# A change to a kernel

A Trainium2 kernel in raw Bass. Each change is traced through the code before it is run; then its result is given, and at the end why.

## The inputs

From the reference program:

~~~python
D_MODEL = 1024
BATCH = 1
SEQ = 1024
DEPTH = 1
DEC_BATCH = 1
DEC_SEQ = 256
PAST_LEN = 128
D_MIX = D_MODEL
HEAD_DIM = 64
D_ATTN = D_MIX // 2
N_HEADS = D_ATTN // HEAD_DIM
N_KV_HEADS = 2
Q_PER_KV = N_HEADS // N_KV_HEADS
D_KV = N_KV_HEADS * HEAD_DIM
D_CONV = D_MIX - D_ATTN
CONV_WIDTH = 31
CONV_PAD = CONV_WIDTH // 2
D_IN = D_ATTN + 2 * D_KV + 2 * D_CONV
N_EXPERTS = 16
CAPACITY_FACTOR = 2
D_EXPERT = D_MODEL
GRID_W = 64
ROPE_THETA = 10000.0
ROPE_AXIS_DIM = HEAD_DIM // 2
Q_BLOCK = 128
EPS = 1e-6
kernel_name = "hybrid_conformer_axialgqa_ec_moe_encoder"
_drawn_inputs = setup_inputs
def setup_inputs(seed: int = 0) -> dict:
    key = jax.random.key(seed)
    ks = jax.random.split(key, 24)
    f32 = jnp.float32
    nrm = lambda k, shape, sc: jax.random.normal(k, shape, f32) * sc
    D = D_MODEL
    return {
        "x_prompt": nrm(ks[0], (BATCH, SEQ, D), 1.0),
        "x_sample": nrm(ks[1], (DEC_BATCH, DEC_SEQ, D), 1.0),
        "c_prompt": nrm(ks[2], (BATCH, D), 1.0),
        "c_sample": nrm(ks[3], (DEC_BATCH, D), 1.0),
        "ada_w": nrm(ks[4], (DEPTH, D, 6 * D), 0.5 * D ** -0.5),
        "ada_b": nrm(ks[5], (DEPTH, 6 * D), 0.02),
        "norm_mix": 1.0 + nrm(ks[6], (DEPTH, D), 0.05),
        "w_in": nrm(ks[7], (DEPTH, D, D_IN), D ** -0.5),
        "q_norm": 1.0 + nrm(ks[8], (DEPTH, HEAD_DIM), 0.05),
        "k_norm": 1.0 + nrm(ks[9], (DEPTH, HEAD_DIM), 0.05),
        "conv_w": nrm(ks[10], (DEPTH, CONV_WIDTH, 1, D_CONV), CONV_WIDTH ** -0.5),
        "conv_b": nrm(ks[11], (DEPTH, D_CONV), 0.02),
        "conv_ln_g": 1.0 + nrm(ks[12], (DEPTH, D_CONV), 0.05),
        "conv_ln_b": nrm(ks[13], (DEPTH, D_CONV), 0.02),
        "w_out": nrm(ks[14], (DEPTH, D_MIX, D), D_MIX ** -0.5),
        "norm_ffn": 1.0 + nrm(ks[15], (DEPTH, D), 0.05),
        "w_router": nrm(ks[16], (DEPTH, D, N_EXPERTS), D ** -0.5),
        "w_gate": nrm(ks[17], (DEPTH, N_EXPERTS, D, D_EXPERT), D ** -0.5),
        "w_up": nrm(ks[18], (DEPTH, N_EXPERTS, D, D_EXPERT), D ** -0.5),
        "w_down": nrm(ks[19], (DEPTH, N_EXPERTS, D_EXPERT, D), D_EXPERT ** -0.5),
    }
def setup_inputs(seed=0):
    import zlib
    import numpy as np
    out = dict(_drawn_inputs(seed))
    spreads = {}
    factors = {'ada_b': 3.94,
     'norm_mix': 6.786,
     'q_norm': 8.0,
     'k_norm': 8.0,
     'conv_b': 8.0,
     'conv_ln_g': 7.046,
     'conv_ln_b': 8.0,
     'norm_ffn': 5.212}
    for name, (base, spread) in spreads.items():
        noise = np.random.default_rng([zlib.crc32(name.encode()), seed]).standard_normal(out[name].shape)
        drawn = base * np.exp(spread * noise) if base else spread * noise
        out[name] = __import__('jax').numpy.asarray(drawn.astype(out[name].dtype))
    for name, factor in factors.items():
        out[name] = (out[name] * factor).astype(out[name].dtype)
    return out
~~~

## The kernel

This version passes the check below. Parts that the changes do not touch are left out, as marked.

~~~python
from contextlib import ExitStack
import numpy as np
import concourse.bass as bass
from concourse import mybir
F32 = mybir.dt.float32
F32R = mybir.dt.float32r
U32 = mybir.dt.uint32
ACT = mybir.ActivationFunctionType
ALU = mybir.AluOpType
AX = mybir.AxisListType
P = 128
D = 1024
KC = D // P
# ... lines 14 to 17 left out
HD = 64
# ... lines 19 to 21 left out
DA = NH * HD
DKV = NKV * HD
DC = D - DA
CC = DC // P
TAPS = 31
PAD = TAPS // 2
D_IN = DA + 2 * DKV + 2 * DC
NQKV = DA + 2 * DKV
# ... lines 30 to 46 left out
ADA_BLOCK = 512
# ... lines 48 to 51 left out
def encoder_layer(nc, x_p, x_s, c_p, c_s, ada_w, ada_b, norm_mix, w_in, q_norm, k_norm, conv_w, conv_b,
                  ln_g, ln_b, w_out, norm_ffn, w_router, w_gate, w_up, w_down, rope_cos, rope_sin,
# ... lines 54 to 58 left out
    Z1 = small + 16384
    Z2 = Z1 + 81920
    Z3 = Z2 + 93184
    at = {"small": small}
    def put(name, shape, dt, offset):
        return nc.alloc_sbuf_tensor_at(name, shape, dt, offset=offset)
    def keep(name, shape, dt=F32):
# ... lines 66 to 68 left out
        assert at["small"] <= Z1
# ... lines 70 to 86 left out
    eps_col = keep("eps_col", [P, 1])
    g_top_p = keep("g_top_p", [P, NE])
    g_top_s = keep("g_top_s", [P, NE])
    i_top_p = keep("i_top_p", [P, NE], U32)
    i_top_s = keep("i_top_s", [P, NE], U32)
    i_row_s = keep("i_row_s", [P, NE], U32)
    i_now = keep("i_now", [P, 4], U32)
    strip_no = keep("strip_no", [P, 1])
    smx = keep("smx", [P, 3, NT])
    mod_rows = keep("mod_rows", [P, ADA_BLOCK])
    rope_c = put("rope_c", [P, 8, 2, HD], F32, at["small"])
    rope_s = put("rope_s", [P, 8, 2, HD], F32, at["small"] + 4096)
    gate1_row = put("gate1_row", [P, 2, D], F32, at["small"])
    assert at["small"] + 8192 <= Z1, at["small"] + 8192 - Z1
    x_in = put("x_in", [P, 2, D], F32, Z1)
    h_t = put("h_t", [P, 2, KC, 2 * P], F32, Z1 + 8192)
    w_in_sb = put("w_in_sb", [P, KC, D_IN], F32, Z1 + 24576)
    ada = [put(f"ada{k}", [P, 4 * ADA_BLOCK], F32, Z2 + 8192 * k if k < KC - 1 else Z1 + 8192) for k in range(KC)]
    rows = put("rows", [ROWS, P], F32, Z3)
    taps_row = put("taps_row", [TAPS, DC], F32, Z3 + 512)
    gains = put("gains", [P, 2, HD], F32, Z3 + 2560)
    ngains = put("ngains", [P, 2, HD], F32, Z3 + 3072)
    cos_sb = put("cos_sb", [P, 8, HD // 2], F32, Z1 + 16384)
    sin_sb = put("sin_sb", [P, 8, HD // 2], F32, Z1 + 17408)
    q_st = put("q_st", [P, NT, NH, P], F32R, Z2)
    k_hi = put("k_hi", [P, NKV, TOK], F32R, Z2 + 40960)
    k_lo = put("k_lo", [P, NKV, TOK], F32R, Z2 + 51200)
    v_one = put("v_one", [P, NT, NKV, HD + 1], F32, Z2 + 61440)
    a_t = put("a_t", [P, CC, A_ROW], F32, Z2 + 71680)
    junk = put("junk", [P, D], F32, Z3 + 4096)
    qk = [put(f"qk{i}", [P, 10, HD], F32, Z3 + 8192 + 2560 * i) for i in range(2)]
    sq = put("sq", [P, 10, HD], F32, Z3 + 13312)
    rot1 = sq
    rot2 = put("rot2", [P, 10, HD], F32, Z3 + 15872)
    sig = put("sig", [P, 2, 2 * P], F32, Z3 + 18432)
    ada2_at = [Z1, Z1 + 8192] + [Z1 + 32768 + 8192 * i for i in range(KC - 2)]
    ada2 = [put(f"ada2_{k}", [P, 4 * ADA_BLOCK], F32, ada2_at[k]) for k in range(KC)]
    diag = [put(f"diag{i}", [P, 2, 4, P], F32, o) for i, o in enumerate((Z1 + 28672, Z3 + 16384))]
    c_t = [put(f"c_t{i}", [P, CC, n], F32, Z3 + 8192 * i) for i, (_, n) in enumerate(SPANS)]
    w_out_sb = put("w_out_sb", [P, KC, D], F32, Z1)
    probs = put("probs", [P, 2, SP_TOK], F32, Z1 + 32768)
    probs_t = put("probs_t", [P, KC, QPK, P], F32, Z1 + 40960)
    mix_t = put("mix_t", [P, CC, TOK], F32, Z1 + 57344)
    q_now = put("q_now", [P, 2, P], F32R, Z1 + 77824)
    out_rows = put("out_rows", [P, QPK, HD], F32, Z1 + 78848)
    rsum = put("rsum", [P, QPK, 1], F32, Z1 + 79872)
    sq_c = [put(f"sq_c{i}", [P, CC, SPANS[i][1]], F32, o) for i, o in enumerate((Z1 + 16384, Z1 + 45056, Z2 + 88064))]
    rt_c = [put(f"rt_c{i}", [P, SPANS[i][1]], F32, o) for i, o in enumerate((Z1 + 24576, Z1 + 53248, Z2 + 92160))]
    rs_c = [put(f"rs_c{i}", [P, SPAN], F32, o) for i, o in enumerate((Z1 + 26624, Z1 + 55296))]
    x_again = put("x_again", [P, 2, D], F32, Z1 + 32768)
    x1 = put("x1", [P, 2, D], F32, Z1 + 40960)
    xn2 = put("xn2", [P, 2, D], F32, Z1 + 49152)
    h2_t = put("h2_t", [P, KC, 2 * P], F32, Z2 + 65536)
    w_hi = put("w_hi", [P, KC, D], F32R, Z2)
    w_lo = put("w_lo", [P, KC, D], F32R, Z1)
    s_hi = put("s_hi", [P, 2, KC, P], F32R, Z2 + 73728)
    mix_lo = put("mix_lo", [P, CC, TOK], F32R, Z1 + 57344)
    c_lo = [put(f"c_lo{i}", [P, CC, n], F32R, Z3 + 8192 * i) for i, (_, n) in enumerate(SPANS)]
# ... lines 145 to 151 left out
    aff_p = put("aff_p", [RANKED, HALF], F32, Z1 + 77824)
    flip = put("flip", [P, P], F32, Z3 + 20480)
# ... lines 154 to 165 left out
    raw = [put(f"raw{i}", [P, KC, D], F32, o) for i, o in enumerate((Z1, Z2, Z2 + 32768))]
    low = [put(f"low{i}", [P, KC, D], F32R, o) for i, o in enumerate((Z1, Z2, Z2 + 32768))]
    high_at = [Z1 + 57344 + 4096 * i for i in range(5)] + [Z1 + 32768 + 4096 * i for i in range(6)] + [Z1 + 77824]
    high = [put(f"high{i}", [P, D], F32R, o) for i, o in enumerate(high_at)]
    assert len(high) == RING
    xg_p = put("xg_p", [CAP_P, D], F32, Z3)
    xg_s = put("xg_s", [CAP_S, D], F32, Z3 + 4096)
    x_hi = put("x_hi", [P, KC, P], F32R, Z3 + 8192)
    x_full = put("x_full", [P, KC, P], F32, Z3 + 12288)
    x_lo = put("x_lo", [P, KC, P], F32R, Z3 + 12288)
    gate2_p = put("gate2_p", [P, D], F32, Z3 + 16384)
    hid = put("hid", [CAP_P, D], F32, Z2 + 65536)
    hid_hi = put("hid_hi", [P, KC, P], F32R, Z2 + 69632)
    hid_lo = put("hid_lo", [P, KC, P], F32R, Z2 + 73728)
    ye_p = put("ye_p", [CAP_P, D], F32, Z2 + 77824)
    diag2 = put("diag2", [P, 2 * KC, P], F32, Z2 + 73728)
    xs_t = put("xs_t", [P, KC, CAP_S], F32, Z2 + 81920)
    hs_t = put("hs_t", [P, KC, CAP_S], F32, Z2 + 82944)
    hid_s = put("hid_s", [2 * CAP_S, 2, D // 4], F32, Z2 + 83968)
    ye_s = put("ye_s", [P, D // 4], F32, Z2 + 86016)
    sil_s = put("sil_s", [P, 2, D // 4], F32, Z2 + 88064)
    gate2_s = put("gate2_s", [P, D // 4], F32, at["small"])
    with ExitStack() as ctx:
        two = [ctx.enter_context(nc.psum_tensor(f"banks{2 * i}", [P, 2, 512], F32)) for i in range(4)]
        def bank(k):
            return two[k // 2][:, k % 2, :]
        def sem(name):
            return ctx.enter_context(nc.semaphore(name))
        rows_loaded = sem("rows_loaded")
# ... lines 195 to 201 stand in the diff
        ident_made = sem("ident_made")
        fills_made = sem("fills_made")
        pad_made = sem("pad_made")
        cols_turned = sem("cols_turned")
        cols_ready = sem("cols_ready")
        silu_ready = sem("silu_ready")
        ada_used = sem("ada_used")
        rows_ready = sem("rows_ready")
        rows_copied = sem("rows_copied")
        rows_turned = sem("rows_turned")
        mod_ready = sem("mod_ready")
        scale_ready = sem("scale_ready")
        gains_scaled = sem("gains_scaled")
        tables_ready = sem("tables_ready")
        x_squared = sem("x_squared")
        x_root = sem("x_root")
        x_recip = sem("x_recip")
        x_normed = sem("x_normed")
# ... lines 220 to 370 left out
            return l + (s0 - 1), l + (t0 - 1), j
        MEAN_BANK = (0, 1, 3)
        VAR_BANK = (1, 1, 3)
        def tile_parts(t_mix, t_c, q):
            o = P * (q % (SPAN // P))
            return t_mix[:, :, P * q:P * (q + 1)], t_c[q // (SPAN // P)][:, :, o:o + P]
        block = ctx.enter_context(nc.Block())
        @block.sync
        def _(sp):
            for r, src, n in ((ROW_C, c_p[0], KC), (ROW_C + KC, c_s[0], KC), (ROW_NMIX, norm_mix[0], KC),
                              (ROW_NFFN, norm_ffn[0], KC), (ROW_CB, conv_b[0], CC), (ROW_LG, ln_g[0], CC),
                              (ROW_LB, ln_b[0], CC), (ROW_AB, ada_b[0], 6 * KC)):
                sp.dma_start(rows[r:r + n, :], src.rearrange("(k q) -> k q", q=P)).then_inc(rows_loaded, 16)
            sp.dma_start(taps_row[:, :], conv_w[0, :, 0, :]).then_inc(rows_loaded, 16)
            ada_view = ada_w[0].rearrange("(k q) n -> k q n", q=P)
            def ada_cols(s):
                c, n = ADA_SETS[s]
                return slice(P * c, P * c + ADA_BLOCK * n)
            for k in range(KC):
# ... lines 390 to 402 stand in the diff
                sp.wait_ge(t_ready[n % 2], n // 2 + 1)
                sp.dma_start(x_in[:, :, :], x_rows(p)).then_inc(x_loaded, 16)
            n = turn_at["x", NPAIR - 1] + 3
            sp.wait_ge(t_ready[n % 2], n // 2 + 1)
            sp.wait_ge(qkv_ready, 2 * NT - 4)
            for k in range(KC):
                if k == 2:
                    sp.wait_ge(qkv_ready, 2 * NT)
                sp.dma_start(ada2[k][:, :], ada_view[k, :, ada_cols(1)]).then_inc(ada_loaded[k // 2], 16)
            for k in range(KC):
                if k < KC - 1:
                    sp.wait_ge(ada_used, (KC - 1) + k + 1)
                else:
                    sp.wait_ge(rows_ready, 2)
                sp.dma_start(ada2[k][:, :], ada_view[k, :, ada_cols(2)]).then_inc(ada_loaded[k // 2], 16)
            sp.wait_ge(rows_ready, 3)
            sp.wait_ge(scaled, CC)
            sp.dma_start(w_out_sb[:, :, :], w_out[0].rearrange("(k q) n -> q k n", q=P)).then_inc(w_out_loaded, 16)
# ... lines 421 to 423 left out
            def load_gate_up(e, h, before=None):
                for i in range(KC // 2):
                    if before is not None:
                        sp.wait_ge(chunk_used, before + KC * h + 2 * i + 2)
                    pair = slice(2 * i, 2 * i + 2)
                    sp.dma_start(raw[h][:, pair, 0:D // 2], gate_view[e, h, :, pair, :]).then_inc(raw_loaded[2 * h + i // 2], 16)
                    sp.dma_start(raw[h][:, pair, D // 2:D], up_view[e, h, :, pair, :]).then_inc(raw_loaded[2 * h + i // 2], 16)
            def load_down(e, before=None):
                for i in range(KC // 2):
                    if before is not None:
                        sp.wait_ge(chunk_used, before + 2 * KC + 2 * i + 2)
                    pair = slice(2 * i, 2 * i + 2)
                    sp.dma_start(raw[2][:, pair, :], down_view[e, :, pair, :]).then_inc(raw_loaded[4 + i // 2], 16)
            for p in range(NPAIR):
                if p == 0:
                    sp.wait_ge(conv_out, 3 * CC)
                    sp.wait_ge(out_copied, STEPS + 1)
                else:
                    sp.wait_ge(x1_ready, 2 * p)
                sp.dma_start(x_again[:, :, :], x_rows(p)).then_inc(x_reloaded, 16)
                if p == NPAIR - 1:
                    sp.wait_ge(mix_ready, NT)
                    load_gate_up(0, 0)
                for a in range(2):
# ... lines 448 to 450 left out
                    sp.wait_ge(x1_ready, q + 1)
                    sp.dma_start(dst_y[P * a:P * (a + 1), :], x1[:, a, :]).then_inc(y_stored[a], 16)
                    sp.wait_ge(xn2_ready, q + 1)
                    sp.dma_start(dst_n[P * a:P * (a + 1), :], xn2[:, a, :]).then_inc(xn_stored[a], 16)
            load_gate_up(0, 1)
            load_down(0)
            with sp.Fori(1, NE) as e:
# ... lines 458 to 462 left out
        def _(pool):
# ... lines 464 to 483 left out
            pool.memset(v_one[:, :, :, HD:HD + 1], 1.0).then_inc(fills_made, 1)
            for q in range(NT):
# ... lines 486 to 489 left out
                pool.tensor_tensor(sq[:, :, :], qk[a][:, :, :], qk[a][:, :, :], ALU.mult).then_inc(sq_ready, 1)
# ... lines 491 to 493 left out
                tab = rope_s[:, q % 8, :, :].rearrange("p g (i b) -> p g i b", b=2)
                for b in range(2):
                    for g, h0, nh in ((0, 0, NH), (1, NH, NKV)):
                        t = tab[:, g:g + 1, :, b].to_broadcast([P, nh, HD // 2])
                        last = pool.tensor_tensor(out[:, h0:h0 + nh, :, b], even[:, h0:h0 + nh, :, 1 - b], t, ALU.mult)
# ... lines 499 to 531 left out
            for i in range(2 * KC):
                pool.tensor_scalar(diag2[:, i, :], ident[:, :], mod[:, GATE2 + i % KC, i // KC:i // KC + 1], None,
                                   ALU.mult).then_inc(diag2_made, 1)
# ... lines 535 to 560 left out
                                        compute_op=ALU.add).then_inc(scattered, 16)
                pool.wait_ge(y_p_ready, e + 2)
                pool.sem_inc(pool_steps, 1)
                pool.indirect_dma_start(y_p[0], bass.IndirectOffsetOnAxis(i_now[:, 2:3], axis=0), ye_p[:, :], None,
                                        compute_op=ALU.add).then_inc(scattered, 16)
                pool.wait_ge(scattered, 32 * e + 32)
                pool.sem_inc(ye_free, 1)
            with pool.Fori(0, NE - 1) as e:
                expert(e, True)
            expert(NE - 1, False)
        @block.scalar
        def _(act):
            act.wait_ge(cols_ready, 1)
            act.wait_ge(pad_made, 1)
            act.activation(silu_pad[:, :, 0:2], cols[:, ROW_C:ROW_C + 2 * KC].rearrange("p (g k) -> p k g", g=2),
                           ACT.Silu).then_inc(silu_ready, 1)
            def copy_rows(s):
                r = STRIP * ADA_SETS[s][1]
                act.wait_ge(rows_ready, s + 1)
                if s:
                    act.wait_ge(rows_turned, s)
                act.activation(mod_rows[0:r, :], bank(2)[0:r, :], ACT.Copy).then_inc(rows_copied, 1)
            copy_rows(0)
            def square_x(p):
                act.wait_ge(x_loaded, 16 * (p + 1))
                if p:
                    act.wait_ge(x_recip, p)
                for a in range(2):
                    if p or a:
                        act.wait_ge(x_squared, 2 * p + a)
                    act.activation(junk[:, :], x_in[:, a, :], ACT.Square, accum_out=ss_x[:, a:a + 1]).then_inc(x_squared, 1)
                act.wait_ge(x_squared, 2 * p + 2)
                act.activation(rt_x[:, :], ss_x[:, :], ACT.Sqrt, scale=1.0 / D, bias=eps_col[:, :]).then_inc(x_root, 1)
            def x_out(p, i):
                n = turn_at["x", p] + i
                act.wait_ge(t_ready[n % 2], n // 2 + 1)
                for c in range(2):
                    k = 2 * i + c
                    last = act.activation(h_t[:, (p + 1) % 2, k, :], bank(n % 2)[:, 256 * c:256 * (c + 1)], ACT.Identity,
                                          scale=a1[:, k, group(p):group(p) + 1],
                                          bias=mod[:, SHIFT1 + k, group(p):group(p) + 1])
                last.then_inc(t_free[n % 2], 1)
            def high_out(p, a, i):
                t = 2 * p + a
                n = turn_at["q", p, a] + i
                act.wait_ge(t_ready[n % 2], n // 2 + 1)
                if i < 2:
                    src = bank(n % 2)[0:HD, :].rearrange("d (h q) -> d h q", h=4)
                    last = act.activation(q_st[0:HD, t, 4 * i:4 * i + 4, :], src, ACT.Copy)
                else:
                    src = bank(n % 2)[0:HD, 0:NKV * P].rearrange("d (j q) -> d j q", j=NKV)
                    act.activation(k_hi[0:HD, :, P * t:P * (t + 1)], src, ACT.Copy)
                    last = act.activation(k_hi[HD:P, :, P * t:P * (t + 1)], src, ACT.Copy)
                last.then_inc(high_ready, 1)
            def copies(p, a):
                q = 2 * p + a
                if q >= 2:
                    n = turn_at["q", p - 1, a] + 2
                    act.wait_ge(t_ready[n % 2], n // 2 + 1)
                act.wait_ge(qkv_ready, 2 * q + 1)
                act.activation(qk[a][:, 0:NH, :], bank(4 + a).rearrange("p (h d) -> p h d", h=NH), ACT.Copy).then_inc(qkv_copied, 1)
                act.wait_ge(qkv_ready, 2 * q + 2)
                act.activation(qk[a][:, NH:NH + NKV, :], bank(6 + a)[:, 0:DKV].rearrange("p (h d) -> p h d", h=NKV), ACT.Copy)
                act.activation(v_one[:, q, :, 0:HD], bank(6 + a)[:, DKV:2 * DKV].rearrange("p (h d) -> p h d", h=NKV),
                               ACT.Copy).then_inc(qkv_copied, 1)
                act.wait_ge(sq_summed, q + 1)
                act.activation(rt_q[:, a, :], ss_q[:, a, :], ACT.Sqrt, scale=1.0 / HD, bias=eps_col[:, :]).then_inc(q_root, 1)
            def sigmoid(p, i):
                n = CC * p + i
                act.wait_ge(u_ready, n + 1)
                if n >= 2:
                    act.wait_ge(u_gated, n - 1)
                act.activation(sig[:, n % 2, :], bank(2 + n % 2)[:, 256:512], ACT.Sigmoid).then_inc(sig_ready, 1)
            act.wait_ge(fills_made, 6)
            square_x(0)
            act.wait_ge(scale_ready, 1)
            x_out(0, 0)
            x_out(0, 2)
            for p in range(NPAIR):
                if p + 1 < NPAIR:
                    square_x(p + 1)
                sigmoid(p, 0)
                if p:
                    high_out(p - 1, 0, 0)
                    high_out(p - 1, 0, 1)
                sigmoid(p, 1)
                if p:
                    high_out(p - 1, 0, 2)
                    high_out(p - 1, 1, 0)
                    high_out(p - 1, 1, 1)
                sigmoid(p, 2)
                if p:
                    high_out(p - 1, 1, 2)
                if p + 1 < NPAIR:
                    x_out(p + 1, 0)
                sigmoid(p, 3)
# ... lines 657 to 667 left out
            def root(s):
                n = SPANS[s][1]
                act.wait_ge(var_ready, s + 1)
                act.activation(rt_c[s][:, :], bank(VAR_BANK[s])[:, 0:n], ACT.Sqrt, scale=1.0 / DC, bias=eps_col[:, :]).then_inc(root_ready, 1)
# ... lines 672 to 679 left out
            copy_rows(1)
            for n in range(4):
                gate_row_out(n)
            copy_rows(2)
# ... lines 684 to 870 left out
        def _(pe):
            pe.wait_ge(ident_made, 2)
            pe.wait_ge(rows_loaded, 16 * 9)
            pe.transpose(bank(0)[:, 0:ROWS], rows[:, :], ident[0:ROWS, 0:ROWS])
            for c in range(CC):
                last = pe.transpose(bank(0)[:, 128 + TAPS * c:128 + TAPS * (c + 1)], taps_row[:, P * c:P * (c + 1)],
                                    ident[0:TAPS, 0:TAPS])
            last.then_inc(cols_turned, 1)
            def mod_step(s, k, w, loaded):
                if s == 0 and k == 0:
                    pe.wait_ge(silu_ready, 1)
                if s and k == 0:
                    pe.wait_ge(rows_copied, s)
                pe.wait_ge(ada_loaded[k // 2], 32 * loaded)
                for j in range(ADA_SETS[s][1]):
                    last = pe.matmul(bank(2)[STRIP * j:STRIP * (j + 1), :], silu_pad[:, k, :], w[:, ADA_BLOCK * j:ADA_BLOCK * (j + 1)],
                                     start=(k == 0), stop=(k == KC - 1))
                last.then_inc(rows_ready if k == KC - 1 else ada_used, 1)
            def mod_turn(s, out):
                r = STRIP * ADA_SETS[s][1]
                pe.wait_ge(rows_copied, s + 1)
# ... lines 892 to 900 stand in the diff
                if n >= 2:
                    pe.wait_ge(t_free[n % 2], n // 2)
                for c in range(2):
                    for a in range(2):
                        last = pe.transpose(bank(n % 2)[:, 256 * c + P * a:256 * c + P * (a + 1)],
                                            x_in[:, a, P * (2 * i + c):P * (2 * i + c + 1)], ident[:, :])
                last.then_inc(t_ready[n % 2], 1)
            def turn_q(p, a, i):
                n = turn_at["q", p, a] + i
                pe.wait_ge(rotated, 2 * p + a + 1)
                pe.wait_ge(t_free[n % 2], n // 2)
                for h in range(4 if i < 2 else NKV):
                    last = pe.transpose(bank(n % 2)[0:HD, P * h:P * (h + 1)], qk[a][:, 4 * i + h, :], ident[:, :])
                last.then_inc(t_ready[n % 2], 1)
            def project_u(p, i, part):
                if i == 0 and part == 0:
                    for b in range(2):
                        n = turn_at["x", p] + 2 + b
                        pe.wait_ge(t_free[n % 2], n // 2 + 1)
                n = CC * p + i
                if n >= 2:
                    pe.wait_ge(u_gated, n - 1)
                col = NQKV + DC * part + P * i
                for k in range(KC):
                    last = pe.matmul(bank(2 + n % 2)[:, 256 * part:256 * part + 256], w_in_sb[:, k, col:col + P],
                                     h_t[:, (p + 1) % 2, k, :], start=(k == 0), stop=(k == KC - 1))
                if part == 1:
                    last.then_inc(u_ready, 1)
            def project_qkv(p, a):
                q = 2 * p + a
                if q >= 2:
                    pe.wait_ge(qkv_copied, 2 * q - 2)
                for b, c0, n in ((4 + a, 0, DA), (6 + a, DA, 2 * DKV)):
                    for k in range(KC):
# ... lines 935 to 943 stand in the diff
                project_u(p, 0, 1)
                project_u(p, 1, 0)
                if p:
# ... lines 947 to 952 stand in the diff
                if p:
                    turn_q(p - 1, 1, 0)
                    turn_q(p - 1, 1, 1)
                project_u(p, 2, 1)
                if p:
                    turn_q(p - 1, 1, 2)
                project_u(p, 3, 0)
                if p + 1 < NPAIR:
                    turn_x(p + 1, 0)
                    turn_x(p + 1, 1)
                project_u(p, 3, 1)
                if p + 1 < NPAIR:
                    turn_x(p + 1, 2)
                    turn_x(p + 1, 3)
                if p == 0:
                    pe.wait_ge(wqkv_loaded, 16)
                    pe.wait_ge(mod_ready, 1)
                project_qkv(p, 0)
# ... lines 971 to 994 left out
            for k in range(KC):
                mod_step(1, k, ada2[k], 2)
            mod_turn(1, 7)
            for n in range(4):
                gate_row(n)
            for k in range(KC):
                mod_step(2, k, ada2[k], 3)
            pe.wait_ge(mod_ready, 2)
            mod_turn(2, 7)
# ... lines 1004 to 1010 left out
            def scores(n, h, j, t0, nk, first=False):
# ... lines 1012 to 1015 left out
                for c in range(0, P * nk, 512):
                    w = min(512, P * nk - c)
                    for part, ks in enumerate((k_hi, k_lo)):
                        last = pe.matmul(two[h % 2][:, c // 512, 0:w], q_now[:, h % 2, :], ks[:, j, k0 + c:k0 + c + w],
                                         start=(part == 0), stop=(part == 1))
# ... lines 1021 to 1030 left out
            def weigh(n, step, h, j, t0, nk):
# ... lines 1032 to 1034 left out
                for k in range(nk):
                    last = pe.matmul(bank(6)[:, (HD + 1) * h:(HD + 1) * (h + 1)], probs_t[:, k, h, :], v_one[:, t0 + k, j, :],
# ... lines 1037 to 1265 left out
                down(e, 3)
                pe.wait_ge(hid_lo_ready, 2 * e + 2)
                if more:
                    pe.wait_ge(y_s_ready, e + 1)
                    strips(e + 1, 0)
                for k in range(4, KC):
                    down(e, k)
            pe.wait_ge(top_ready, 5)
            pe.wait_ge(gate2_ready, 2)
            pe.sem_inc(chunk_used, RING)
            turn_xs(0)
            turn_x_rows(0)
            pe.wait_ge(xs_scaled, 1)
            strips(0, 0)
            with pe.Fori(0, NE - 1) as e:
                expert(e, True)
            expert(NE - 1, False)
        @block.vector
        def _(dve):
# ... lines 1285 to 1306 stand in the diff
                dve.wait_ge(x_recip, p + 1)
                for a in range(2):
                    dve.tensor_scalar(x_in[:, a, :], x_in[:, a, :], rs_x[:, a:a + 1], None, ALU.mult).then_inc(x_normed, 1)
            norm_x(0)
            dve.wait_ge(rows_turned, 1)
            dve.wait_ge(cols_ready, 2)
            def mod_cols(s, turned=7):
                c0, nb = ADA_SETS[s]
                for j in range(nb):
                    c = c0 + 4 * j
                    bias = cols[:, ROW_AB + c:ROW_AB + c + 4].unsqueeze(2).to_broadcast([P, 4, 2])
                    turn = bank(turned).rearrange("p (i r) -> p i r", i=4)[:, :, STRIP * j:STRIP * j + 2]
                    last = dve.tensor_tensor(mod[:, c:c + 4, :], turn, bias, ALU.add)
                last.then_inc(mod_ready, 1)
            mod_cols(0)
            dve.wait_ge(mod_ready, 1)
            def scale_of(out, norm_row, scale_col):
                gain = cols[:, norm_row:norm_row + KC].unsqueeze(2).to_broadcast([P, KC, 2])
                dve.scalar_tensor_tensor(out=out[:, :, :], in0=mod[:, scale_col:scale_col + KC, :], scalar=1.0, in1=gain,
                                         op0=ALU.add, op1=ALU.mult).then_inc(scale_ready, 1)
            scale_of(a1, ROW_NMIX, SCALE1)
            dve.wait_ge(scale_ready, 1)
            def x_out(p, i):
# ... lines 1330 to 1332 left out
                for c in range(2):
                    k = 2 * i + c
                    last = dve.tensor_scalar(h_t[:, (p + 1) % 2, k, :], bank(n % 2)[:, 256 * c:256 * (c + 1)], a1[:, k, g:g + 1],
                                             mod[:, SHIFT1 + k, g:g + 1], ALU.mult, ALU.add)
                last.then_inc(t_free[n % 2], 1)
            def low_out(p, a, i):
# ... lines 1339 to 1341 left out
                if i < 2:
                    src = bank(n % 2)[0:HD, :].rearrange("d (h q) -> d h q", h=4)
                    last = dve.tensor_tensor(q_st[HD:P, t, 4 * i:4 * i + 4, :], src,
                                             q_st[0:HD, t, 4 * i:4 * i + 4, :].bitcast(F32), ALU.subtract)
                else:
                    src = bank(n % 2)[0:HD, 0:NKV * P].rearrange("d (j q) -> d j q", j=NKV)
                    for lo in (0, HD):
                        last = dve.tensor_tensor(k_lo[lo:lo + HD, :, P * t:P * (t + 1)], src,
                                                 k_hi[0:HD, :, P * t:P * (t + 1)].bitcast(F32), ALU.subtract)
                last.then_inc(t_free[n % 2], 1)
            def qk_norm(q):
# ... lines 1353 to 1358 left out
                dve.tensor_tensor(qk[a][:, :, :], qk[a][:, :, :], rs_q[:, a, :].unsqueeze(2).to_broadcast([P, 10, HD]),
                                  ALU.mult).then_inc(q_normed, 1)
                dve.wait_ge(q_normed, q + 1)
                for g, h0, nh in ((0, 0, NH), (1, NH, NKV)):
                    tab = rope_c[:, q % 8, g:g + 1, :].to_broadcast([P, nh, HD])
                    dve.tensor_tensor(rot1[:, h0:h0 + nh, :], qk[a][:, h0:h0 + nh, :], tab, ALU.mult).then_inc(rot1_ready, 1)
# ... lines 1365 to 1367 left out
            def gate_u(p, i):
                n = CC * p + i
                dve.wait_ge(sig_ready, n + 1)
                dve.tensor_tensor(a_t[:, i, a_cols(p):a_cols(p) + 2 * P], bank(2 + n % 2)[:, 0:256], sig[:, n % 2, :],
                                  ALU.mult).then_inc(u_gated, 1)
            def tap(s, c, k):
                o, n = SPANS[s]
                if isinstance(k, int) and k == 0:
                    dve.tensor_scalar(c_t[s][:, c, :], a_t[:, c, o:o + n], taps[:, c, 0:1], cols[:, ROW_CB + c:ROW_CB + c + 1],
                                      ALU.mult, ALU.add).then_inc(conv_done[s], 1)
                else:
                    dve.wait_ge(conv_done[s], k * CC + (c + 1 - CC))
                    dve.scalar_tensor_tensor(out=c_t[s][:, c, :], in0=a_t[:, c, bass.ds(k + o, n)], scalar=taps[:, c, bass.ds(k, 1)],
                                             in1=c_t[s][:, c, :], op0=ALU.mult, op1=ALU.add).then_inc(conv_done[s], 1)
            def some_taps(s, first, last):
                for i in range(first, last):
                    tap(s, i % CC, i // CC)
            BESIDE = 40
            def beside(p, first, last):
                if p >= NPAIR - 2:
                    o = BESIDE * (p - NPAIR + 2)
                    some_taps(0, o + first, o + last)
            x_out(0, 1)
            x_out(0, 3)
            for p in range(NPAIR):
                if p + 1 < NPAIR:
                    norm_x(p + 1)
                if p == NPAIR - 2:
# ... lines 1396 to 1401 stand in the diff
                    low_out(p - 1, 0, 1)
                beside(p, 4, 6)
                gate_u(p, 1)
                if p:
                    low_out(p - 1, 0, 2)
                beside(p, 6, 10)
                if p:
                    low_out(p - 1, 1, 0)
                    low_out(p - 1, 1, 1)
                beside(p, 10, 12)
                gate_u(p, 2)
                if p:
                    low_out(p - 1, 1, 2)
                beside(p, 12, 16)
                if p + 1 < NPAIR:
                    x_out(p + 1, 1)
                beside(p, 16, 20)
                gate_u(p, 3)
                if p + 1 < NPAIR:
# ... lines 1421 to 1428 left out
            def centre(s):
                dve.wait_ge(mean_ready, s + 1)
                for c in range(CC):
                    dve.scalar_tensor_tensor(out=c_t[s][:, c, :], in0=bank(MEAN_BANK[s])[:, 0:SPANS[s][1]], scalar=-1.0 / DC,
                                             in1=c_t[s][:, c, :], op0=ALU.mult, op1=ALU.add).then_inc(centred, 1)
            def scale_span(s):
# ... lines 1435 to 1442 left out
                for c in range(CC):
                    dve.tensor_tensor(c_t[s][:, c, :], c_t[s][:, c, :], rs[:, 0:n], ALU.mult).then_inc(scaled, 1)
# ... lines 1445 to 1448 left out
            def gate_diag(n):
                for i in range(4):
                    k = GATE1 + 4 * (n % 2) + i
                    dve.tensor_scalar(diag[n // 2][:, n % 2, i, :], ident[:, :], mod[:, k, n // 2:n // 2 + 1], None, ALU.mult).then_inc(diag_ready, 1)
# ... lines 1453 to 1478 left out
            def divide(step):
                dve.wait_ge(weighed, step * QPK + 2 * QPK)
                o = bank(6)[:, 0:QPK * (HD + 1)].rearrange("q (h d) -> q h d", h=QPK)
                dve.reciprocal(rsum[:, :, :], o[:, :, HD:HD + 1]).then_inc(sums_inverted, 1)
                dve.wait_ge(sums_inverted, step + 1)
                dve.tensor_tensor(out_rows[:, :, :], o[:, :, 0:HD], rsum[:, :, :].to_broadcast([P, QPK, HD]), ALU.mult).then_inc(out_divided, 1)
# ... lines 1485 to 1537 left out
            def gate_mix(q):
# ... lines 1539 to 1544 left out
                dve.tensor_tensor(x1[:, a, :], two[a][:, :, :].rearrange("p b n -> p (b n)"), gate1_row[:, g, :], ALU.mult).then_inc(mix_gated, 1)
            def norm_x1(q):
# ... lines 1547 to 1550 left out
                dve.tensor_scalar(xn2[:, a, :], x1[:, a, :], rs_x[:, 0:1], None, ALU.mult).then_inc(xn2_ready, 1)
            def h2_out(p):
# ... lines 1553 to 1555 left out
                for i in range(1, 4, 2):
                    n = 4 * p + i
                    dve.wait_ge(t2_ready[n % 2], n // 2 + 1)
                    for c in range(2):
                        k = 2 * i + c
                        last = dve.tensor_scalar(h2_t[:, k, :], bank(4 + n % 2)[:, 256 * c:256 * (c + 1)], a2[:, k, g:g + 1],
                                                 mod[:, SHIFT2 + k, g:g + 1], ALU.mult, ALU.add)
# ... lines 1563 to 1582 left out
            def shift_logits(g, lg, v, m):
# ... lines 1584 to 1586 left out
                dve.tensor_tensor(v, lg, m.unsqueeze(len(m.shape)).to_broadcast(list(v.shape)), ALU.subtract).then_inc(router_shifted, 1)
            def affinities(g, v, m, inv):
# ... lines 1589 to 1593 left out
                dve.tensor_tensor(v, v, inv.unsqueeze(len(inv.shape)).to_broadcast(list(v.shape)), ALU.mult).then_inc(aff_ready, 1)
# ... lines 1595 to 1639 left out
            dve.tensor_copy(top_s4[:, 0, :, :], top_s[:, 0:1, :].to_broadcast([NE, 4, CAP_S])).then_inc(top_float, 1)
            dve.tensor_copy(top_s4[:, 1, :, :], idx_s[:, :].unsqueeze(1).to_broadcast([NE, 4, CAP_S])).then_inc(top_float, 1)
# ... lines 1642 to 1645 left out
            dve.tensor_scalar(i_row_s[:, :], bank(0)[:, 2 * RANKED + NE:2 * RANKED + 2 * NE], 4.0, strip_no[:, 0:1],
                              ALU.mult, ALU.add).then_inc(top_ready, 1)
# ... lines 1648 to 1656 left out
            dve.tensor_tensor(idx_step[:, :], idx_step[:, :], from_low[:, :], ALU.mult).then_inc(idx_chosen, 1)
# ... lines 1658 to 1665 left out
            def x_scale(e):
                for h in range(2):
                    dve.wait_ge(x_turned, 2 * e + h + 1)
                    for i in range(4):
                        k = 4 * h + i
                        last = dve.tensor_scalar(x_full[:, k, :], bank(h)[:, P * i:P * (i + 1)], a2[:, k, 0:1], mod[:, SHIFT2 + k, 0:1],
                                                 ALU.mult, ALU.add)
# ... lines 1673 to 1678 left out
            def up_strips(e, h):
                dve.wait_ge(sil_s_ready, 2 * e + h + 1)
                dve.tensor_tensor(hid_s[:, h, :], sil_s[2 * CAP_S:4 * CAP_S, h, :], bank(6)[2 * CAP_S:4 * CAP_S, 256 * h:256 * h + 256],
                                  ALU.mult).then_inc(hid_s_ready, 1)
            def up_rows(e, h):
                dve.wait_ge(sil_ready, 2 * e + h + 1)
                half = slice(512 * h, 512 * h + 512)
                dve.tensor_tensor(hid[:, half], hid[:, half], bank(2 * h + 1), ALU.mult).then_inc(hid_ready, 1)
# ... lines 1687 to 1691 left out
            def y_strips(e):
                dve.wait_ge(ye_free, e + 1)
                dve.wait_ge(strips_done, STREAM * e + STREAM)
                dve.scalar_tensor_tensor(out=ye_s[:, :], in0=bank(6)[:, 0:256], scalar=g_top_s[:, bass.ds(e, 1)], in1=gate2_s[:, :],
                                         op0=ALU.mult, op1=ALU.mult).then_inc(y_s_ready, 1)
            def y_rows(e):
                dve.wait_ge(chunk_used, RING + STREAM * e + STREAM)
                for h in range(2):
                    half = slice(512 * h, 512 * h + 512)
                    last = dve.scalar_tensor_tensor(out=ye_p[:, half], in0=bank(4 + h), scalar=g_top_p[:, bass.ds(e, 1)],
                                                    in1=gate2_p[:, half], op0=ALU.mult, op1=ALU.mult)
# ... lines 1703 to 1742 left out
def rope_tables():
    pos = np.arange(SP_TOK)
    inv = (10000.0 ** (-np.arange(0, HD // 2, 2, dtype=np.float32) / np.float32(HD // 2))).astype(np.float32)
# ... lines 1746 to 1749 left out
_INS = ["x_prompt", "x_sample", "c_prompt", "c_sample", "ada_w", "ada_b", "norm_mix", "w_in", "q_norm", "k_norm",
# ... lines 1751 to 1766 left out
~~~

## The check

Each version is built for the chip and then run in the instruction-level simulator with its race detector on. The run must end, and the outputs must be finite and agree with the reference within bounds. A version can fail by a data race, a semaphore race, a deadlock, NaN or inf, wrong values, a read of memory that it has not written, or a refusal by the build. The simulator fills memory that was never written with NaN and refuses most reads of bytes that still belong to an earlier tile.

## Change 1, to the kernel above

~~~diff
--- before.py
+++ after.py
@@ -195,7 +195,7 @@
         gains_loaded = sem("gains_loaded")
         router_loaded = sem("router_loaded")
         ada_loaded = [sem(f"ada_loaded{k}") for k in range(KC // 2)]
-        wu_loaded = sem("wu_loaded")
+        wu_loaded = [sem(f"wu_loaded{h}") for h in range(2)]
         wqkv_loaded = sem("wqkv_loaded")
         w_out_loaded = sem("w_out_loaded")
         x_loaded = sem("x_loaded")
@@ -390,13 +390,16 @@
                 sp.dma_start(ada[k][:, :], ada_view[k, :, ada_cols(0)]).then_inc(ada_loaded[k // 2], 16)
                 if k == 3:
                     sp.dma_start(x_in[:, :, :], x_rows(0)).then_inc(x_loaded, 16)
-                    sp.dma_start(gains[:, 0, :], q_norm[0].partition_broadcast(P)).then_inc(gains_loaded, 16)
-                    sp.dma_start(gains[:, 1, :], k_norm[0].partition_broadcast(P)).then_inc(gains_loaded, 16)
-                    sp.dma_start(cos_sb[:, :, :], rope_cos.rearrange("(t q) i -> q t i", q=P)).then_inc(gains_loaded, 16)
-                    sp.dma_start(sin_sb[:, :, :], rope_sin.rearrange("(t q) i -> q t i", q=P)).then_inc(gains_loaded, 16)
             w_view = w_in[0].rearrange("(k q) n -> q k n", q=P)
-            sp.dma_start(w_in_sb[:, :, NQKV:], w_view[:, :, NQKV:]).then_inc(wu_loaded, 16)
+            for h in range(2):
+                for part in range(2):
+                    c = NQKV + DC * part + 256 * h
+                    sp.dma_start(w_in_sb[:, :, c:c + 256], w_view[:, :, c:c + 256]).then_inc(wu_loaded[h], 16)
             sp.dma_start(w_in_sb[:, :, 0:NQKV], w_view[:, :, 0:NQKV]).then_inc(wqkv_loaded, 16)
+            sp.dma_start(gains[:, 0, :], q_norm[0].partition_broadcast(P)).then_inc(gains_loaded, 16)
+            sp.dma_start(gains[:, 1, :], k_norm[0].partition_broadcast(P)).then_inc(gains_loaded, 16)
+            sp.dma_start(cos_sb[:, :, :], rope_cos.rearrange("(t q) i -> q t i", q=P)).then_inc(gains_loaded, 16)
+            sp.dma_start(sin_sb[:, :, :], rope_sin.rearrange("(t q) i -> q t i", q=P)).then_inc(gains_loaded, 16)
             sp.dma_start(router[:, :, :], w_router[0].rearrange("(k q) e -> q k e", q=P)).then_inc(router_loaded, 16)
             for p in range(1, NPAIR):
                 n = turn_at["x", p - 1] + 3
@@ -892,9 +895,8 @@
                 for i in range(4):
                     last = pe.transpose(bank(out)[:, P * i:P * i + r], mod_rows[0:r, P * i:P * (i + 1)], ident[0:r, 0:r])
                 last.then_inc(rows_turned, 1)
-            for k in range(KC):
+            for k in range(KC - 2):
                 mod_step(0, k, ada[k], 1)
-            mod_turn(0, 7)
             def turn_x(p, i):
                 n = turn_at["x", p] + i
                 pe.wait_ge(x_normed, 2 * p + 2)
@@ -935,9 +937,14 @@
                         last = pe.matmul(bank(b)[:, 0:n], h_t[:, (p + 1) % 2, k, P * a:P * (a + 1)], w_in_sb[:, k, c0:c0 + n],
                                          start=(k == 0), stop=(k == KC - 1))
                     last.then_inc(qkv_ready, 1)
-            for i in range(4):
-                turn_x(0, i)
-            pe.wait_ge(wu_loaded, 16)
+            turn_x(0, 0)
+            turn_x(0, 1)
+            for k in range(KC - 2, KC):
+                mod_step(0, k, ada[k], 1)
+            mod_turn(0, 7)
+            turn_x(0, 2)
+            turn_x(0, 3)
+            pe.wait_ge(wu_loaded[0], 32)
             pe.wait_ge(rows_copied, 1)
             for p in range(NPAIR):
                 project_u(p, 0, 0)
@@ -947,6 +954,8 @@
                     turn_q(p - 1, 0, 0)
                     turn_q(p - 1, 0, 1)
                 project_u(p, 1, 1)
+                if p == 0:
+                    pe.wait_ge(wu_loaded[1], 32)
                 if p:
                     turn_q(p - 1, 0, 2)
                 project_u(p, 2, 0)
@@ -1285,22 +1294,23 @@
             dve.wait_ge(cols_turned, 1)
             dve.tensor_copy(cols[:, :], bank(0)[:, 0:ROWS]).then_inc(cols_ready, 1)
             dve.tensor_copy(taps[:, :, :], bank(0)[:, 128:128 + CC * TAPS].rearrange("p (c t) -> p c t", c=CC)).then_inc(cols_ready, 1)
-            dve.wait_ge(gains_loaded, 64)
-            dve.tensor_scalar(gains[:, 0, :], gains[:, 0, :], HD ** -0.5, None, ALU.mult).then_inc(gains_scaled, 1)
-            dve.wait_ge(gains_scaled, 1)
-            dve.tensor_scalar(ngains[:, :, :], gains[:, :, :], -1.0, None, ALU.mult).then_inc(gains_scaled, 1)
-            dve.wait_ge(gains_scaled, 2)
-            for g in range(2):
-                gain = gains[:, g, :].rearrange("p (i b) -> p i b", b=2)
-                ngain = ngains[:, g, :].rearrange("p (i b) -> p i b", b=2)
-                out_c = rope_c[:, :, g, :].rearrange("p t (i b) -> p t i b", b=2)
-                out_s = rope_s[:, :, g, :].rearrange("p t (i b) -> p t i b", b=2)
-                def over_tiles(v):
-                    return v.unsqueeze(1).to_broadcast([P, 8, HD // 2])
-                for b in range(2):
-                    dve.tensor_tensor(out_c[:, :, :, b], cos_sb[:, :, :], over_tiles(gain[:, :, b]), ALU.mult).then_inc(tables_ready, 1)
-                dve.tensor_tensor(out_s[:, :, :, 0], sin_sb[:, :, :], over_tiles(ngain[:, :, 1]), ALU.mult).then_inc(tables_ready, 1)
-                dve.tensor_tensor(out_s[:, :, :, 1], sin_sb[:, :, :], over_tiles(gain[:, :, 0]), ALU.mult).then_inc(tables_ready, 1)
+            def make_tables():
+                dve.wait_ge(gains_loaded, 64)
+                dve.tensor_scalar(gains[:, 0, :], gains[:, 0, :], HD ** -0.5, None, ALU.mult).then_inc(gains_scaled, 1)
+                dve.wait_ge(gains_scaled, 1)
+                dve.tensor_scalar(ngains[:, :, :], gains[:, :, :], -1.0, None, ALU.mult).then_inc(gains_scaled, 1)
+                dve.wait_ge(gains_scaled, 2)
+                for g in range(2):
+                    gain = gains[:, g, :].rearrange("p (i b) -> p i b", b=2)
+                    ngain = ngains[:, g, :].rearrange("p (i b) -> p i b", b=2)
+                    out_c = rope_c[:, :, g, :].rearrange("p t (i b) -> p t i b", b=2)
+                    out_s = rope_s[:, :, g, :].rearrange("p t (i b) -> p t i b", b=2)
+                    def over_tiles(v):
+                        return v.unsqueeze(1).to_broadcast([P, 8, HD // 2])
+                    for b in range(2):
+                        dve.tensor_tensor(out_c[:, :, :, b], cos_sb[:, :, :], over_tiles(gain[:, :, b]), ALU.mult).then_inc(tables_ready, 1)
+                    dve.tensor_tensor(out_s[:, :, :, 0], sin_sb[:, :, :], over_tiles(ngain[:, :, 1]), ALU.mult).then_inc(tables_ready, 1)
+                    dve.tensor_tensor(out_s[:, :, :, 1], sin_sb[:, :, :], over_tiles(gain[:, :, 0]), ALU.mult).then_inc(tables_ready, 1)
             def norm_x(p):
                 dve.wait_ge(x_root, p + 1)
                 dve.reciprocal(rs_x[:, :], rt_x[:, :]).then_inc(x_recip, 1)
@@ -1396,6 +1406,8 @@
                     dve.wait_ge(x_squared, NT)
                     dve.wait_ge(fills_made, 6)
                 gate_u(p, 0)
+                if p == 0:
+                    make_tables()
                 beside(p, 0, 4)
                 if p:
                     low_out(p - 1, 0, 0)
~~~

### Trace

**Step 1. The hunks in order.**
- Hunk 1: `wu_loaded` becomes a list of two semaphores.
- Hunk 2 (SP): the four `gains_loaded` DMAs (`gains` twice, `cos_sb`, `sin_sb`) move behind the `w_in_sb` loads. The single load of columns `NQKV:` becomes four loads of 256 columns, two per `wu_loaded[h]`.
- Hunk 3 (PE): the first `mod_step(0, k, ...)` loop stops at `KC - 2`, and `mod_turn(0, 7)` leaves that place.
- Hunk 4 (PE): the order becomes `turn_x(0, 0)`, `turn_x(0, 1)`, then `mod_step` for k = 6 and 7, `mod_turn(0, 7)`, `turn_x(0, 2)`, `turn_x(0, 3)`, then a wait on `wu_loaded[0]` for 32. Banks 0, 1, 2 and 7 are involved.
- Hunk 5 (PE): a wait on `wu_loaded[1]` for 32 is added after `project_u(0, 1, 1)`.
- Hunk 6 (DVE): table making becomes `make_tables()`, no longer run before `norm_x(0)`.
- Hunk 7 (DVE): `make_tables()` is called after `gate_u(0, 0)`.

**Step 2. Do the `w_in_sb` pieces cover the same columns?** DA = 512, DKV = 128, DC = 512, so NQKV = 768 and D_IN = 1792. The starts for (h, part) are 768, 1280, 1024 and 1536, each 256 wide, which is 768..1792 without gaps. `project_u(p, i, part)` reads from `NQKV + DC * part + P * i`: i = 0 and 1 lie in h = 0, while i = 2 and 3 lie in h = 1. Each semaphore gets 2 × 16 = 32, and the waits ask for the full 32. The wait on `wu_loaded[1]` precedes `project_u(p, 2, 0)`. This is closed by those lines and the full-count rule of the Trainium skill's DMA page.

**Step 3. Can PE reach `mod_step(0, 6)`?** The PE order is now `mod_step` k = 0..5, then `turn_x(0, 0)`. That begins with `pe.wait_ge(x_normed, 2 * p + 2)`, which for p = 0 is `x_normed >= 2`. The question is who raises `x_normed`, and whether that depends on PE work still to come.

**Step 4. DVE side.** `x_normed` is raised in `norm_x(p)`, once per `a`, so `norm_x(0)` gives 2. That function starts with `dve.wait_ge(x_root, p + 1)`, here `x_root >= 1`. Before it, DVE needs `cols_turned`, which PE gives with its first transposes. The moved `gains_loaded` wait is no longer in front. DVE therefore stands at `x_root >= 1`.

**Step 5. ACT side.** `x_root` is raised at the end of `square_x(p)`. The ACT block runs as follows: the Silu activation, then `copy_rows(0)`, then (after function definitions) `act.wait_ge(fills_made, 6)` and `square_x(0)`. The call `copy_rows(0)` comes first, and its opening line is `act.wait_ge(rows_ready, s + 1)`, here `rows_ready >= 1`. The diff leaves the scalar block alone. The Trainium skill's PSUM page describes the ScalarE queue as strict FIFO, so `square_x(0)` cannot pass that wait.

**Step 6. Who raises `rows_ready`?** In `mod_step`: `last.then_inc(rows_ready if k == KC - 1 else ada_used, 1)`. Only k = 7 raises it, and with set 0 that call now stands after `turn_x(0, 0)` and `turn_x(0, 1)`. k = 0..5 raise `ada_used` to 6 instead.

The ring closes. PE at `turn_x(0, 0)` waits for `x_normed` 2; DVE at `norm_x(0)` waits for `x_root` 1; ACT at `copy_rows(0)` waits for `rows_ready` 1; that increment sits behind PE's own wait. Before the change, all eight `mod_step` calls preceded `turn_x`, so ACT could copy the rows and go on.

**Step 7. Could some other increment break the ring?** The printed increments of `x_normed`, `x_root` and `rows_ready` are those three. The later `mod_step(1, ...)` calls lie further down PE, behind the same wait. The omitted Pool, ScalarE and VectorE lines are not guessed at; ScalarE's call and its order are printed in full up to `square_x(0)`. PE's program order also holds: its page allows only LDWEIGHTS to be pulled ahead, and an operand load raises no `rows_ready`.

**Step 8. The moved `cos_sb` and `sin_sb` loads.** `h_t` starts at Z1 + 8192, with halves of 8 × 256 × 4 = 8192 bytes. `h_t[:, 1]`, used for p = 0, spans Z1 + 16384..24576. `cos_sb` is at Z1 + 16384 and `sin_sb` at Z1 + 17408, 1024 bytes each: exactly `h_t[:, 1, 0, :]` and `h_t[:, 1, 1, :]`. ACT's `x_out(0, 0)` writes these, and PE's `project_u(0, ...)` reads them.

Previously `make_tables`' work ended on DVE before `scale_of(a1, ...)`, whose `scale_ready` ACT awaits. Now no wait ties the DMAs to `x_out(0, 0)`, and the tables are read after `gate_u(0, 0)`. This is an unordered overwrite, a second fault. It needs ACT to reach `x_out(0, 0)`, which lies behind step 6's ring.

**Step 9. Accesses before the ring.** With ACT stopped, the moved loads meet no other writer: `ada[7]` ends at Z1 + 16384 and `w_in_sb` begins at Z1 + 24576. `gains` sits at Z3 + 2560, past `taps_row` (Z3 + 512 plus 2048 bytes). No race turns up earlier. `mod_step` k = 0..5 writes bank 2 alone.

**Step 10. Weighing.** The circular wait depends on no timing and comes within the first stage; the overlap of `cos_sb` with `h_t` is real but lies behind it. The forecast is a hang, with PE, DVE and ACT each waiting on the next.

Verdict before the run: it deadlocks (chance of passing: 2 in 100).

### Result

The version deadlocked.

~~~text
DeadlockException: Deadlock detected!
simulate(): machine quiescent with 49 timeline(s) still parked — deadlock:
  core 0 I-2146: parked on SemWait { wait: SyncWait { sync_type: semaphore, id: 129, ant_name: Some("x_normed"), wait_mode: sem_ge_imm, wait_value: Some(2), wait_reg: None }, receive_overhead_ns: 29 }
  core 0 I-226: parked on SemWait { wait: SyncWait { sync_type: semaphore, id: 131, ant_name: Some("t_ready1"), wait_mode: sem_ge_imm, wait_value: Some(2), wait_reg: None }, receive_overhead_ns: 0 }
  core 0 I-463: parked on SemWait { wait: SyncWait { sync_type: semaphore, id: 138, ant_name: Some("qkv_copied"), wait_mode: sem_ge_imm, wait_value: Some(2), wait_reg: None }, receive_overhead_ns: 35 }
~~~

## Trying a fix

Step 6 found the ring: I-2146, parked on x_normed 2, is PE's turn_x(0, 0). A repair must let ACT run square_x(0) before copy_rows(0). Step 8's overlap lies behind it; cos_sb and sin_sb need bytes outside h_t, such as the gap between v_one and a_t.

~~~diff
--- before.py
+++ after.py
@@ -107,6 +107,6 @@
     gains = put("gains", [P, 2, HD], F32, Z3 + 2560)
     ngains = put("ngains", [P, 2, HD], F32, Z3 + 3072)
-    cos_sb = put("cos_sb", [P, 8, HD // 2], F32, Z1 + 16384)
-    sin_sb = put("sin_sb", [P, 8, HD // 2], F32, Z1 + 17408)
+    cos_sb = put("cos_sb", [P, 8, HD // 2], F32, Z2 + 67584)
+    sin_sb = put("sin_sb", [P, 8, HD // 2], F32, Z2 + 68608)
     q_st = put("q_st", [P, NT, NH, P], F32R, Z2)
     k_hi = put("k_hi", [P, NKV, TOK], F32R, Z2 + 40960)
@@ -584,5 +584,4 @@
                     act.wait_ge(rows_turned, s)
                 act.activation(mod_rows[0:r, :], bank(2)[0:r, :], ACT.Copy).then_inc(rows_copied, 1)
-            copy_rows(0)
             def square_x(p):
                 act.wait_ge(x_loaded, 16 * (p + 1))
@@ -637,4 +636,5 @@
             act.wait_ge(fills_made, 6)
             square_x(0)
+            copy_rows(0)
             act.wait_ge(scale_ready, 1)
             x_out(0, 0)
~~~

square_x(0) needs only x_loaded and fills_made, so x_root and x_normed arrive, PE reaches mod_step 7, and copy_rows(0) follows. v_one takes 10 * 2 * 65 * 4 = 5200 bytes and ends at Z2 + 66640; the tables take Z2 + 67584 to 69632, below a_t at 71680. h2_t covers them much later. The remaining risk is in left-out lines: a Pool wait ahead of fills_made, or a missing tables_ready wait. A pass is likely. Chance of passing: 84 in 100.

The patched version passed the check.

The patch cures the ring and keeps each hunk of change 1. It moves `copy_rows(0)` behind `square_x(0)`; with change 1's PE order `rows_ready` comes only after `x_normed`, so `copy_rows(0)` already depended on `x_loaded`. The table move was not run alone, and the patched version was not run on a chip. The forecast's "needs only x_loaded and fills_made" is false: `square_x(0)` also waits on its own `x_squared`, and `cols_ready` and `pad_made` stand ahead of it in ACT's block. Its "must" is too strong: moving set 0's last two `mod_step` calls back ahead of `turn_x(0, 0)` would break the ring as well, but would take back part of change 1.

## Why change 1 failed

The deciding rule comes from the code: an increment that stands behind a wait depending on it, through other engines' program order, never comes. Before the change `copy_rows(0)` ahead of `square_x(0)` was harmless, because no `mod_step` of set 0 stood behind a `turn_x`.

A chip would hang too (not run): the ScalarE queue is strict FIFO on the Trainium skill's PSUM page, and its hang guide lists unsatisfiable semaphore waits as a cause.

The trace in hindsight. Steps 5 and 6 decided it, and they hold. The message confirms PE's end of the ring; its printed lines do not show the DVE and ACT waits, which follow from the code.

The second fault in step 8 recounts correctly: `cos_sb` and `sin_sb` were the k = 0 and 1 slices of `h_t[:, 1]`. No run shows it: the ring came first in the failing version, and the patched version cures both at once, with the tables at Z2 + 67584 and Z2 + 68608, between `v_one` and `a_t`.

To carry over. When work on one in-order engine is moved behind a new wait, follow that wait back through the other engines' program order and check that none of them first waits for an increment that the moved work makes.
